# A change to a kernel

A Trainium2 kernel in raw Bass. Each change is traced through the code before it is run; then its result is given, and at the end why.

## The inputs

From the reference program:

~~~python
D_MODEL = 1024
BATCH = 1
SEQ = 256
DEPTH = 2
CHUNK = 64
QBLK = 128
N_ATTN_HEADS = 8
ATTN_HEAD_DIM = 64
N_IDX_HEADS = 8
IDX_HEAD_DIM = 64
TOPK_MAX = 256
N_GLA_HEADS = 4
GLA_HEAD_K = 64
GLA_HEAD_V = 128
GLA_GATE_RANK = 16
GLA_GATE_TAU = 16.0
D_FF = 2816
PLE_DIM = 256
EPS = 1e-6
ATTN_W = N_ATTN_HEADS * ATTN_HEAD_DIM
IDX_Q_W = N_IDX_HEADS * IDX_HEAD_DIM
GLA_K_W = N_GLA_HEADS * GLA_HEAD_K
GLA_V_W = N_GLA_HEADS * GLA_HEAD_V
SPLIT_SIZES = (ATTN_W, ATTN_W, ATTN_W, IDX_Q_W, IDX_HEAD_DIM, N_IDX_HEADS,
               GLA_K_W, GLA_K_W, GLA_V_W, GLA_V_W, GLA_GATE_RANK, D_MODEL, D_MODEL)
W_IN = 5720
kernel_name = "hybrid_dsa_gla_macaron_ple"
_drawn_inputs = setup_inputs
def setup_inputs(seed: int = 0) -> dict:
    key = jax.random.key(seed)
    ks = jax.random.split(key, 24)
    nrm = lambda k, shape, fan: jax.random.normal(k, shape, jnp.float32) * (fan ** -0.5)
    gain = lambda k, shape: 1.0 + 0.01 * jax.random.normal(k, shape, jnp.float32)
    L = DEPTH
    return {
        "x": jax.random.normal(ks[0], (BATCH, SEQ, D_MODEL), jnp.float32),
        "p": jax.random.normal(ks[1], (DEPTH, BATCH, SEQ, PLE_DIM), jnp.float32),
        "w_in": nrm(ks[2], (L, D_MODEL, W_IN), D_MODEL),
        "gla_gate_w2": nrm(ks[3], (L, GLA_GATE_RANK, GLA_K_W), GLA_GATE_RANK),
        "gla_gate_b": 0.1 * jax.random.normal(ks[4], (L, GLA_K_W), jnp.float32),
        "gla_norm": gain(ks[5], (L, GLA_HEAD_V)),
        "w_branch_a": nrm(ks[6], (L, ATTN_W, D_MODEL), ATTN_W),
        "w_branch_b": nrm(ks[7], (L, GLA_V_W, D_MODEL), GLA_V_W),
        "w_out": nrm(ks[8], (L, D_MODEL, D_MODEL), D_MODEL),
        "norm_ff1": gain(ks[9], (L, D_MODEL)),
        "norm_mix": gain(ks[10], (L, D_MODEL)),
        "norm_ff2": gain(ks[11], (L, D_MODEL)),
        "norm_ple": gain(ks[12], (L, D_MODEL)),
        "ff1_w_gate": nrm(ks[13], (L, D_MODEL, D_FF), D_MODEL),
        "ff1_w_up": nrm(ks[14], (L, D_MODEL, D_FF), D_MODEL),
        "ff1_w_down": nrm(ks[15], (L, D_FF, D_MODEL), D_FF),
        "ff2_w_gate": nrm(ks[16], (L, D_MODEL, D_FF), D_MODEL),
        "ff2_w_up": nrm(ks[17], (L, D_MODEL, D_FF), D_MODEL),
        "ff2_w_down": nrm(ks[18], (L, D_FF, D_MODEL), D_FF),
        "ple_w_proj": nrm(ks[19], (L, PLE_DIM, D_MODEL), PLE_DIM),
        "ple_w_gate": nrm(ks[20], (L, D_MODEL, D_MODEL), D_MODEL),
        "norm_final": gain(ks[21], (D_MODEL,)),
    }
def setup_inputs(seed=0):
    import zlib
    import numpy as np
    out = dict(_drawn_inputs(seed))
    spreads = {}
    factors = {'gla_gate_b': 3.043,
     'gla_norm': 8.0,
     'norm_ff1': 4.909,
     'norm_mix': 3.511,
     'norm_ff2': 8.0,
     'norm_ple': 8.0,
     'norm_final': 5.49}
    for name, (base, spread) in spreads.items():
        noise = np.random.default_rng([zlib.crc32(name.encode()), seed]).standard_normal(out[name].shape)
        drawn = base * np.exp(spread * noise) if base else spread * noise
        out[name] = __import__('jax').numpy.asarray(drawn.astype(out[name].dtype))
    for name, factor in factors.items():
        out[name] = (out[name] * factor).astype(out[name].dtype)
    return out
~~~

## The kernel

This version passes the check below. Parts that the changes do not touch are left out, as marked.

~~~python
from contextlib import ExitStack
import numpy as np
import concourse.bass as bass
from concourse import mybir
F32 = mybir.dt.float32
F32R = mybir.dt.float32r
ACT = mybir.ActivationFunctionType
ALU = mybir.AluOpType
AX_X = mybir.AxisListType.X
P = 128
EPS = 1e-6
N_FF = 11
# ... lines 13 to 17 left out
PROJ = FF2 + 3 * N_FF
PGATE = PROJ + 1
CHUNKS = PGATE + 4
# ... lines 21 to 23 left out
LAST_TILES = (5, 7)
UP_BANKS = (6, 7, 0, 1, 2, 3)
SLOTS = 3
T = 256
D = 1024
LO_PLACE = 128
MOVING_PLACE = 192
BEFORE_HB = 96
TURNS = CHUNKS // SLOTS
HEAD_WORDS = 16
# ... lines 34 to 40 stand in the diff
IW_ROW, GA_ROWS = 80, (slice(64, 80), slice(96, 112))
JOBS = ["av0", "av1", "small", "iq0", "iq1", "wi"] + [f"sc{j}" for j in range(8)] + [
    "gq", "gk", "glog0", "glog1", "aq0", "aq1", "ak0", "ak1", "gv0", "gv1", "kdT", "lg0", "lg1", "gr0", "gr1", "U0", "U1"]
for _j in range(7):
    JOBS += [f"mg{_j}", f"pT{_j}", f"lv{_j}0", f"lv{_j}1"]
# ... lines 46 to 50 left out
BANK_OF = {j: i % MIX_BANKS for i, j in enumerate(j for j in JOBS[:JOBS.index("mg0")] if j != "glog1")}
# ... lines 52 to 55 left out
INDEX_OF = {j: sum(1 for i in JOBS[:n] if BANK_OF[i] == BANK_OF[j]) for n, j in enumerate(JOBS)}
# ... lines 57 to 61 left out
FILL_OF = {j: sum(1 for i in FILLED_JOBS[:n + 1] if BANK_OF[i] == BANK_OF[j]) for n, j in enumerate(FILLED_JOBS)}
STEPS = [(qt, r, m) for qt in range(2) for m in range(2) for r in range(2)]
# ... lines 64 to 66 left out
VECTOR_STEPS, SCALAR_STEPS, POOL_STEPS = 65, 8, 14
def hybrid_trunk(nc, a, out):
    L_N = a["gla_gate_w2"].shape[0]
    with ExitStack() as ctx:
        def sb(name, shape, dt=F32):
            line = 16
            held = ctx.enter_context(nc.sbuf_tensor(name, [*shape[:-1], -(-shape[-1] // line) * line], dt))
            return held[(slice(None),) * (len(shape) - 1) + (slice(0, shape[-1]),)]
        def sem(name):
            return ctx.enter_context(nc.semaphore(name))
        psum = ctx.enter_context(nc.psum_tensor("psum", [P, 8, 512], F32))
        bank = [psum[:, b, :] for b in range(8)]
# ... lines 79 to 82 left out
        raw = sb("raw", [P, SLOTS, 2048])
        w_hi = sb("w_hi", [P, SLOTS, 2048], F32R)
        sb("before_w_lo", [P, LO_PLACE // 4])
        w_lo = sb("w_lo", [P, SLOTS, 2048], F32R)
# ... lines 87 to 94 left out
        rb = sb("rb", [P, T])
# ... lines 96 to 98 left out
        diag = total.rearrange("p (a t) -> p a t", a=2)
        ones_r = sb("ones_r", [P, P], F32R)
        ones = ones_r.bitcast(F32)
# ... lines 102 to 104 left out
        gate_sum, gate_act, up_sum, gated_up = (gates[:, 2 * i:2 * i + 2, :] for i in range(4))
# ... lines 106 to 160 left out
        final = gates[:, 8:16, :]
        last_squared = relu[:, 1, :].rearrange("p (c t) -> p c t", t=T)
# ... lines 163 to 167 left out
        def both(t):
            return t.unsqueeze(1).to_broadcast([P, 2, t.shape[-1]])
        def high(pair):
            return psum[:, pair:pair + 2, 0:T]
        landed = [sem(f"landed{s}") for s in range(SLOTS)]
        hi_ready = [sem(f"hi_ready{s}") for s in range(SLOTS)]
        lo_ready = [sem(f"lo_ready{s}") for s in range(SLOTS)]
        chunk_done = [sem(f"chunk_done{s}") for s in range(SLOTS)]
        half_landed = sem("half_landed")
        piece_hi = sem("piece_hi")
        piece_lo = sem("piece_lo")
# ... lines 179 to 189 left out
        h_hi_ready = sem("h_hi_ready")
# ... lines 191 to 198 left out
        rb_sum = sem("rb_sum")
# ... lines 200 to 208 left out
        p_lo = sem("p_lo")
        pgate_scaled = sem("pgate_scaled")
        pgate_tanh = sem("pgate_tanh")
        tile_ready = sem("tile_ready")
        tile_scaled = sem("tile_scaled")
# ... lines 214 to 219 stand in the diff
        filled = [sem(f"filled{b}") for b in range(MIX_BANKS)]
        drained = [sem(f"drained{b}") for b in range(MIX_BANKS)]
        vector_step = sem("vector_step")
        scalar_step = sem("scalar_step")
        pool_step = sem("pool_step")
# ... lines 225 to 246 left out
        stored = sem("stored")
        pe_ticks, dve_ticks, pool_ticks, sp_ticks = (sem(f"{e}_ticks") for e in ("pe", "dve", "pool", "sp"))
# ... lines 249 to 254 left out
        def turn(L, n, g=0):
# ... lines 256 to 264 left out
        def piece(i):
            return slice(512 * i, 512 * i + 512)
        block = ctx.enter_context(nc.Block())
        @block.sync
        def _(sp):
            def chunk(L, n):
                s, t = turn(L, n)
                if L or n >= SLOTS:
                    sp.wait_ge(lo_ready[s], t - 1 + START)
                    wait_stands_alone(sp, sp_ticks)
                at = L * CHUNKS + n
                sp.dma_start(raw[:, s, :], a["weights"][at]).then_inc(landed[s], 16)
            def layer(L, last):
                for n in range(SLOTS, CHUNKS if last else CHUNKS + SLOTS):
                    if n == SMALL + 6:
                        wait_drained(sp, L, "small")
                        wait_stands_alone(sp, sp_ticks)
                        sp.dma_start(ikT[64:128, 0, :], ikT[0:64, 1, :]).then_inc(keys_copied, 16)
                    chunk(L, n)
                    if n == SMALL_LOADS:
                        sp.wait_ge(h_ready, of_norm(L, 0, 4))
                        wait_stands_alone(sp, sp_ticks)
                        sp.dma_start(gains[:, 1:5, :], a["gains"][L, :, 1:5, :]).then_inc(layer_landed, 16)
                        for c in range(2):
                            sp.dma_start(w2[GA_ROWS[c], c * P:(c + 1) * P], a["gla_gate_w2"][L, :, c * P:(c + 1) * P]).then_inc(layer_landed, 16)
                        sp.dma_start(gbias[:, :], a["gla_gate_b"][L].rearrange("(c p) -> p c", p=P),
                                     allow_slow_non_contiguous=True).then_inc(layer_landed, 16)
                        sp.dma_start(gnorm[:, :], a["gla_norm"][L].rearrange("(o n) -> o n", o=1).to_broadcast([P, P])
                                     ).then_inc(layer_landed, 16)
                        if L == 0:
                            sp.dma_start(consts[:, P:], a["consts"][:, P:]).then_inc(masks_landed, 16)
                    if n == FF2 + 8:
                        sp.wait_ge(hidden_lo, L * 22 + 12)
                        wait_stands_alone(sp, sp_ticks)
                        sp.dma_start(p_in, a["p"][L]).then_inc(p_landed, 16)
            for i in range(2):
                part = slice(*X_HALVES[i])
                sp.dma_start(x_all[:, part], a["x"][:, part]).then_inc(x_landed[i], 16)
                half = slice(1024 * i, 1024 * i + 1024)
                sp.dma_start(raw[:, 0, half], a["weights"][0, :, half]).then_inc(landed[0] if i else half_landed, 16)
            chunk(0, 1)
            chunk(0, 2)
            sp.dma_start(ident, a["consts"][:, 0:P]).then_inc(const_landed, 16)
# ... lines 308 to 317 stand in the diff
                s, t = turn(L, n, g)
                pe.wait_ge(lo_ready[s], t + START)
                return s
            def three(o, lh, ll, rh, rl, start, stop):
                pe.matmul(o, lh, rh, start=start, stop=False)
                pe.matmul(o, ll, rh, start=False, stop=False)
                return pe.matmul(o, lh, rl, start=False, stop=stop)
            def by_columns(s, o, h, columns=(0, 1)):
                wh, wl = (w[:, s, :].rearrange("p (k n) -> p k n", n=256) for w in (w_hi, w_lo))
# ... lines 327 to 331 left out
            def pairs(s, first, h, c, ks):
                wh, wl = (w[:, s, :].rearrange("p (k n) -> p k n", n=256) for w in (w_hi, w_lo))
# ... lines 334 to 340 left out
            def by_tokens(s, o, h, ks, first, last, ahead=None):
                wh, wl = (w[:, s, :].rearrange("p (k n) -> p k n", n=512) for w in (w_hi, w_lo))
                for i, k in enumerate(ks):
                    if ahead is not None:
                        ahead(k)
                    for t in range(2):
                        mm = three(o(t), h[0][:, k, t * P:(t + 1) * P], h[1][:, k, t * P:(t + 1) * P],
                                   wh[:, i, :], wl[:, i, :], first and i == 0, last and i == len(ks) - 1)
                return mm.then_inc(chunk_done[s], 1)
            def token_sums(L, k, b):
                pe.wait_ge(sq_added, of_norm(L, k, 4) + START)
                for t in range(2):
                    mm = pe.matmul(bank[b][:, T + t:T + t + 1], total[:, t * P:(t + 1) * P], ones[:, 0:1], start=True, stop=True)
                mm.then_inc(sums_done, 1)
            def spread(L, k, b):
                pe.wait_ge(diag_done, L * 4 + k + 1)
# ... lines 357 to 362 stand in the diff
                          ).then_inc(rb_sum, 1)
            def ffn(L, off, f, h):
                F = L * 22 + f * 11
                k = 2 * f
                first = L == 0 and f == 0
                s = operands(L, off) if f else turn(L, off)[0]
                for m in range(4):
                    if f == 0 and m < 3:
                        pe.wait_ge(piece_lo, L * 3 + m + 1)
# ... lines 372 to 404 left out
                for c in range(N_FF):
                    s = operands(L, off + DOWN + c)
                    wh, wl = (w[:, s, :].rearrange("p (u n) -> p u n", n=256) for w in (w_hi, w_lo))
# ... lines 408 to 422 left out
            def mix(L):
# ... lines 424 to 430 left out
                def scores(qT_, kT_, name, j):
# ... lines 432 to 435 left out
                    for i in range(2):
                        for r in range(2):
                            rows = slice(64 * r, 64 * r + 64)
# ... lines 439 to 621 left out
                def branch(n, c, xh, xl, i, half):
                    s = operands(L, n + i) if half == 0 else turn(L, n + i)[0]
                    wh, wl = (w[:, s, :].rearrange("p (k n) -> p k n", n=512) for w in (w_hi, w_lo))
                    name = f"{c}{2 * i + half}"
                    wait_free(pe, L, name)
                    for cc in range(2):
                        cs = slice((2 * half + cc) * P, (2 * half + cc + 1) * P)
# ... lines 629 to 631 left out
                    if half == 0:
# ... lines 633 to 635 left out
                def first_branch():
                    s = operands(L, BRA)
                    wh, wl = (w[:, s, :].rearrange("p (k n) -> p k n", n=512) for w in (w_hi, w_lo))
                    wait_free(pe, L, "ya0")
                    wait_drained(pe, L, "mg7")
                    for k in range(4):
                        if k % 2 == 0:
                            wait_drained(pe, L, "oa3" if k else "oa2")
                        for cc in range(2):
                            cs = slice(cc * P, (cc + 1) * P)
# ... lines 646 to 655 left out
                for i in range(2):
                    for half in range(2):
                        branch(BRB, "yb", obT_hi, obT_lo, i, half)
                for i in range(4):
# ... lines 660 to 664 left out
                    if i == 0:
                        for b, (k0, ready) in enumerate(((0, 2), (4, 3), (6, 4))):
# ... lines 667 to 670 left out
                        continue
# ... lines 672 to 674 left out
            def embed(L):
                s = operands(L, PROJ)
                pe.wait_ge(p_lo, L + 1)
                wh, wl = (w[:, s, :].rearrange("p (k n) -> p k n", n=1024) for w in (w_hi, w_lo))
# ... lines 679 to 684 left out
                for i in range(4):
                    s = operands(L, PGATE + i)
# ... lines 687 to 692 left out
                    else:
                        pe.wait_ge(pgate_scaled, L * 4 + 2)
                        pairs(s, LAST_TILES[0], hA, 0, range(8)).then_inc(tile_ready, 1)
                        pairs(s, LAST_TILES[1] - 1, hA, 1, range(8)).then_inc(chunk_done[s], 1)
# ... lines 697 to 700 left out
            for _ in range(WARM):
                pe.matmul(bank[7][:, 0:P], ones[:, :], ones[:, :], start=True, stop=True)
            for L in range(L_N):
                ffn(L, FF1, 0, hB)
                mix(L)
                ffn(L, FF2, 1, hA)
# ... lines 707 to 716 stand in the diff
            spread(L_N, 0, 4)
        @block.scalar
        def _(act):
            steps = [0]
            def step(L, ins):
                ins.then_inc(scalar_step, 1)
                steps[0] += 1
                act.wait_ge(scalar_step, L * SCALAR_STEPS + steps[0])
            def split(L, n, g=0):
                s, t = turn(L, n, g)
                act.wait_ge(landed[s], t * 16)
                act.wait_ge(chunk_done[s], t - 1 + START)
                act.activation(w_hi[:, s, :], raw[:, s, :], ACT.Copy).then_inc(hi_ready[s], 1)
            def chunk_products(L, n, g=0):
                s, t = turn(L, n, g)
                act.wait_ge(chunk_done[s], t + START)
            def squares(L, k, m):
                act.wait_ge(sq_added, of_norm(L, k, m) + START)
                act.activation(squared[:, :, :], x[:, 2 * m:2 * m + 2, :], ACT.Square).then_inc(sq_done, 1)
            def take_pair(L, k, m, h, squares_too=True):
# ... lines 737 to 740 left out
                for c in (2 * m, 2 * m + 1):
                    dst = final[:, c, :] if h is None else h[0][:, c, :]
                    ins = act.activation(dst, x[:, c, :], ACT.Copy, scale=gains[:, k, c:c + 1])
                ins.then_inc(h_hi_ready, 1)
                if squares_too:
                    squares(L, k, m)
            def split_pieces(L, n):
                s, t = turn(L, n)
                act.wait_ge(landed[s], t * 16)
                act.wait_ge(chunk_done[s], t - 1 + START)
                for i in range(4):
                    act.activation(w_hi[:, s, piece(i)], raw[:, s, piece(i)], ACT.Copy).then_inc(piece_hi if i < 3 else hi_ready[s], 1)
            def take_rb(L, k, b):
                act.wait_ge(rb_sum, L * 4 + k + 1)
                act.activation(rb[:, :], bank[b][:, 0:T], ACT.Copy).then_inc(rb_ready, 1)
            def ffn(L, off, f, k, h):
                F = L * 22 + f * 11
# ... lines 758 to 763 stand in the diff
                    act.wait_ge(gate_scaled, F + g + 1)
                    act.activation(gate_act, gate_sum, ACT.Silu).then_inc(silu_done, 1)
                    if g:
                        split(L, n + 4)
                    act.wait_ge(hidden_done, F + g + 1)
                    act.activation(hid[0][:, 2 * g:2 * g + 2, :], gated_up, ACT.Copy).then_inc(hidden_hi, 1)
                for c in range(N_FF):
# ... lines 771 to 774 left out
                    if f == 1 and c == 0:
                        act.wait_ge(p_landed, (L + 1) * 16)
                        act.activation(small_hi[:, 2, :], p_in, ACT.Copy).then_inc(p_hi, 1)
            def take(L, job, dst, func=ACT.Copy, scale=1.0, n=512):
                act.activation(dst, bank[BANK_OF[job]][:, 0:n], func, scale=scale).then_inc(drained[BANK_OF[job]], 1)
            def flat(t):
                return t.rearrange("p a b -> p (a b)")
            def mix(L):
                split(L, MIX + 3)
                take_rb(L, 1, 6)
                chunk_products(L, AV + 1)
                split(L, MIX + 4)
                for t in range(2):
                    take(L, f"av{t}", v[:, t, :], scale=rstd[:, t:t + 1])
                split(L, MIX + 5)
                for i in range(2):
                    chunk_products(L, IQ + i)
# ... lines 792 to 795 left out
                act.activation(wi[:, :, :], bank[BANK_OF["wi"]][:, 0:2 * P].rearrange("p (t c) -> p t c", t=2)[:, :, IW_ROW:IW_ROW + 8], ACT.Copy,
                               scale=float(64 ** -0.5 * 8 ** -0.5)).then_inc(drained[BANK_OF["wi"]], 1)
# ... lines 798 to 814 left out
                step(L, act.activation(decay_abs, zg[:, :], ACT.Abs))
                step(L, act.activation(decay_ln, decay_abs, ACT.Exp, scale=-1.0))
                act.activation(decay_ln, decay_ln, ACT.Ln, bias=1.0).then_inc(gla_exp, 1)
                chunk_products(L, AQ)
                take(L, "aq0", flat(qT[:, 0:2, :]))
                split(L, MIX + 10)
                chunk_products(L, AQ + 1)
# ... lines 822 to 824 left out
                act.activation(qdec[:, :], bcum[:, :], ACT.Exp, scale=1.0 / 16)
                act.activation(dec[:, :], bcum[:, 63:512:64], ACT.Exp, scale=1.0 / 16).then_inc(gla_exp, 1)
                act.wait_ge(lev_dist, L * 7 + 1)
                act.activation(lev[:, :], dist[:, :], ACT.Exp, scale=-1.0 / 16).then_inc(gla_exp, 1)
# ... lines 829 to 831 left out
                chunk_products(L, GV + 1)
                for t in range(2):
                    take(L, f"gv{t}", gv[:, t, :], scale=rstd[:, t:t + 1])
# ... lines 835 to 838 left out
                def exps(j):
# ... lines 840 to 843 left out
                    for i in range(2):
                        ins = act.activation(prob[:, j % 2, i * nk:(i + 1) * nk], relu[:, j % 2, i * nk:(i + 1) * nk], ACT.Exp,
                                             scale=r_eighth[:, STEPS[j][0]:STEPS[j][0] + 1], bias=nmx[:, j % 2, i:i + 1], accum_out=psums[:, j % 2, i:i + 1])
                    ins.then_inc(prob_exp, 1)
                exps(0)
                chunk_products(L, GR + 1)
                for t in range(2):
                    act.activation(gsilu[:, t, :], bank[BANK_OF[f"gr{t}"]][:, :], ACT.Tanh, scale=r_half[:, t:t + 1]).then_inc(gr_tanh, 1)
                exps(1)
                split(L, MIX + 17)
                def round_oa(n):
                    qt, _, m = STEPS[2 * n]
                    wait_filled(act, L, f"oa{n}")
                    act.activation(oa_hi[:, 2 * m:2 * m + 2, qt * P:(qt + 1) * P],
                                   bank[BANK_OF[f"oa{n}"]][:, 0:2 * P].rearrange("p (i q) -> p i q", i=2),
                                   ACT.Copy).then_inc(oa_hi_ready, 1)
# ... lines 860 to 867 left out
                for j in range(8):
                    chunk_products(L, MGA + j)
                    if j == 7:
                        take_prob(7)
                    if j < 6:
                        act.wait_ge(lev_dist, L * 7 + 2 + j)
                        act.wait_ge(lev_ready, L * 8 + 2 + j)
                        step(L, act.activation(lev[:, :], dist[:, :], ACT.Abs))
                        act.activation(lev[:, :], lev[:, :], ACT.Exp, scale=-1.0 / 16).then_inc(gla_exp, 1)
# ... lines 877 to 881 left out
                    act.activation(gate, gate, ACT.Tanh, scale=0.5).then_inc(mix_tanh, 1)
                    if j < 7:
                        take_prob(j)
                for q in range(4):
# ... lines 886 to 889 left out
                    for pair in range(2):
                        h = 2 * pair + hh
                        ins = act.activation(go[:, t, h * P:(h + 1) * P], bank[BANK_OF[f"go{q}"]][:, pair * P:(pair + 1) * P],
                                             ACT.Square, accum_out=gss[:, 4 * t + h:4 * t + h + 1])
                    ins.then_inc(gss_done, 1)
                for t in range(2):
                    wait_filled(act, L, f"gT{t}")
                    act.activation(obT_hi[:, :, t * P:(t + 1) * P], bank[BANK_OF[f"gT{t}"]][:, :].rearrange("p (h t) -> p h t", h=4),
                                   ACT.Copy).then_inc(gT_hi_ready, 1)
                split(L, BRB + 1)
                split(L, WOUT)
                for i in range(4):
                    act.wait_ge(merged, L * 4 + i + 1)
                    act.activation(hB[0][:, 2 * i:2 * i + 2, :], gate_b[:, 2 * i:2 * i + 2, :], ACT.Copy).then_inc(merged_hi, 1)
# ... lines 904 to 910 left out
            def embed(L, last):
                split(L, PROJ + 3)
                take_rb(L, 3, 7)
                for i in range(3):
                    n = PGATE + i
                    act.wait_ge(pgate_scaled, L * 4 + i + 1)
                    act.activation(gate_act, gate_sum, ACT.Tanh, scale=0.5).then_inc(pgate_tanh, 1)
                    if n + 3 == CHUNKS and not last:
                        split_pieces(L, n + 3)
# ... lines 920 to 926 stand in the diff
                        squares(L, 4, 2)
                    act.wait_ge(x_done if c else tile_added, (L * 16 + 16) if c else (L + 1))
                    if last:
                        act.activation(last_squared[:, c, :], x[:, 6 + c, :], ACT.Square).then_inc(last_squares, 1)
                    else:
# ... lines 932 to 937 stand in the diff
                    squares(L, 4, 3)
                    split(L, PGATE + 6)
            start_counts(act, drained)
            def layer(L, last):
                ffn(L, FF1, 0, 1, hA)
                mix(L)
                ffn(L, FF2, 1, 3, hA)
                embed(L, last)
                assert steps[0] == SCALAR_STEPS, steps
                steps[0] = 0
            act.wait_ge(half_ready, 1)
            act.activation(rsum[:, 0, :], half_neg[:, 0:2], ACT.Copy)
            for i in range(2):
                act.wait_ge(x_landed[i], 16)
                for m in (2 * i, 2 * i + 1):
# ... lines 953 to 960 stand in the diff
            for i in range(4):
                act.activation(w_hi[:, 1, piece(i)], raw[:, 1, piece(i)], ACT.Copy).then_inc(next_hi if i < 3 else hi_ready[1], 1)
                if i == 1:
# ... lines 964 to 973 stand in the diff
            def step(L, ins):
                ins.then_inc(pool_step, 1)
                steps[0] += 1
                pool.wait_ge(pool_step, L * POOL_STEPS + steps[0])
            def root(L, out_, done):
                pool.tensor_tensor(out_, out_, half_neg[:, 0:out_.shape[1]], ALU.pow).then_inc(done, 1)
            def norm(L, k, pairs=4):
                for m in range(pairs):
                    pool.wait_ge(sq_done, of_norm(L, k, m + 1))
                    if m == 0:
                        pool.tensor_tensor(total[:, :], squared[:, 0, :], squared[:, 1, :], ALU.add).then_inc(sq_added, 1)
                    else:
                        pool.wait_ge(sq_added, of_norm(L, k, m) + START)
                        step(L, pool.tensor_tensor(total[:, :], total[:, :], squared[:, 0, :], ALU.add))
                        pool.tensor_tensor(total[:, :], total[:, :], squared[:, 1, :], ALU.add).then_inc(sq_added, 1)
# ... lines 989 to 991 left out
            pool.memset(ones[:, :], 1.0).then_inc(ones_ready, 1)
# ... lines 993 to 995 left out
            before = steps[0]
            def layer(L, last):
# ... lines 998 to 1000 left out
                pool.tensor_tensor(klev[:, :], gkT[:, :], lev[:, :], ALU.mult).then_inc(lev_ready, 1)
                pool.tensor_tensor(qdec[:, :], gqT[:, :], qdec[:, :], ALU.mult).then_inc(lev_ready, 1)
                for j in range(7):
                    if j < 6:
                        pool.wait_ge(gla_exp, L * 9 + 4 + j)
                        wait_filled(pool, L, f"lv{j}1" if j else "kdT")
                        pool.tensor_tensor(klev[:, :], gkT[:, :], lev[:, :], ALU.mult)
                        pool.tensor_tensor(qlev[:, :], gqT[:, :], lev[:, :], ALU.mult).then_inc(lev_ready, 1)
                    if j:
                        for hh in range(2):
# ... lines 1011 to 1014 left out
                            pool.tensor_tensor(at, at, masked[:, hh, 0:128].rearrange("p (n w) -> p n w", w=1 << j - 1), ALU.add
                                               ).then_inc(masked_added, 1)
                for t in range(2):
# ... lines 1018 to 1020 left out
                    step(L, pool.tensor_scalar(gr, gss[:, 4 * t:4 * t + 4], 1.0 / P, EPS, ALU.mult, ALU.add))
                    root(L, gr, grstd_done)
                norm(L, 2)
                norm(L, 3)
                norm(L, 4, 3 if last else 4)
                assert steps[0] == POOL_STEPS + before - last, steps
                steps[0] = before
# ... lines 1028 to 1033 stand in the diff
            def step(L, ins):
                ins.then_inc(vector_step, 1)
                steps[0] += 1
                dve.wait_ge(vector_step, L * VECTOR_STEPS + steps[0])
            def split(L, n, g=0):
                s, t = turn(L, n, g)
                dve.wait_ge(hi_ready[s], t)
                dve.tensor_tensor(w_lo[:, s, :], raw[:, s, :], w_hi[:, s, :].bitcast(F32), ALU.subtract).then_inc(lo_ready[s], 1)
            def chunk_products(L, n, g=0):
                s, t = turn(L, n, g)
                dve.wait_ge(chunk_done[s], t + START)
            def split_pieces(L, n):
                s, t = turn(L, n)
                for i in range(4):
                    if i < 3:
                        dve.wait_ge(piece_hi, (L + 1) * 3 + i + 1)
                    else:
                        dve.wait_ge(hi_ready[s], t)
                    dve.tensor_tensor(w_lo[:, s, piece(i)], raw[:, s, piece(i)], w_hi[:, s, piece(i)].bitcast(F32), ALU.subtract
                                      ).then_inc(piece_lo if i < 3 else lo_ready[s], 1)
            def next_piece(i):
                dve.tensor_tensor(w_lo[:, 1, piece(i)], raw[:, 1, piece(i)], w_hi[:, 1, piece(i)].bitcast(F32), ALU.subtract
                                  ).then_inc(next_lo if i < 3 else lo_ready[1], 1)
            def rest_pair(L, k, m, h):
                dve.wait_ge(h_hi_ready, of_norm(L, k, m + 1))
                for c in (2 * m, 2 * m + 1):
                    ins = dve.scalar_tensor_tensor(out=h[1][:, c, :], in0=x[:, c, :], scalar=gains[:, k, c:c + 1],
                                                   in1=h[0][:, c, :].bitcast(F32), op0=ALU.mult, op1=ALU.subtract)
                ins.then_inc(h_ready, 1)
            def add_half(L, m, first):
                xs = x[:, 2 * m:2 * m + 2, :]
                dve.scalar_tensor_tensor(out=xs, in0=high(first), scalar=0.5, in1=xs, op0=ALU.mult, op1=ALU.add
                                         ).then_inc(x_done, 1)
            def mean_square(L, k, b):
                dve.wait_ge(sums_done, L * 4 + k + 1)
                dve.tensor_scalar(mean[:, :], bank[b][:, T:T + 2], 1.0 / D, EPS, ALU.mult, ALU.add).then_inc(mean_done, 1)
                dve.wait_ge(rstd_done, L * 4 + k + 1)
                roots = rstd[:, :].unsqueeze(2).to_broadcast([P, 2, P])
                if L * 4 + k == L_N * 4:
                    dve.tensor_tensor(diag[:, :, :], both(ident), roots, ALU.mult).then_inc(diag_done, 1)
                    return
                dve.tensor_tensor(diag_hi[:, :, :], both(ident), roots, ALU.mult).then_inc(diag_rounded, 1)
                dve.wait_ge(diag_rounded, L * 4 + k + 1)
                for t in range(2):
                    ins = dve.scalar_tensor_tensor(out=diag_lo[:, t, :], in0=ident, scalar=rstd[:, t:t + 1],
                                                   in1=diag_hi[:, t, :].bitcast(F32), op0=ALU.mult, op1=ALU.subtract)
                ins.then_inc(diag_done, 1)
            def products(q):
                return high(2 * q) if q < 2 else tiles(UP_BANKS[(q - 2) % 6])
            def ffn(L, off, f, k, h):
                F = L * 22 + f * 11
                for g in range(N_FF):
# ... lines 1086 to 1093 left out
                    chunk_products(L, n)
                    dve.tensor_tensor(gate_sum, products(2 * g), both(rb), ALU.mult).then_inc(gate_scaled, 1)
                    if g:
                        split(L, n + 3)
                    chunk_products(L, n + 1)
                    dve.tensor_tensor(up_sum, products(2 * g + 1), both(rb), ALU.mult).then_inc(up_scaled, 1)
                    dve.wait_ge(up_scaled, F + g + 1)
                    dve.wait_ge(silu_done, F + g + 1)
                    dve.tensor_tensor(gated_up, up_sum, gate_act, ALU.mult).then_inc(hidden_done, 1)
# ... lines 1103 to 1105 left out
                    dve.tensor_tensor(hid[1][:, 2 * g:2 * g + 2, :], gated_up, hid[0][:, 2 * g:2 * g + 2, :].bitcast(F32),
                                      ALU.subtract).then_inc(hidden_lo, 1)
                for c in range(N_FF):
                    n = off + DOWN + c
                    if c in (2, 5, 8, 10):
# ... lines 1111 to 1113 left out
                        else:
                            chunk_products(L, n)
# ... lines 1116 to 1120 left out
                    if f == 1 and c == 0:
                        dve.wait_ge(p_hi, L + 1)
                        dve.tensor_tensor(small_lo[:, 2, :], p_in, small_hi[:, 2, :].bitcast(F32), ALU.subtract).then_inc(p_lo, 1)
            def tiles(b):
                return bank[b].rearrange("p (c t) -> p c t", t=T)
            def two_tiles(job):
                return tiles(BANK_OF[job])
            def take(L, job, dst):
                dve.tensor_tensor(dst, two_tiles(job), both(rb), ALU.mult).then_inc(drained[BANK_OF[job]], 1)
            def top_k(L, qt, halfway=None):
# ... lines 1131 to 1140 left out
                dve.tensor_scalar(selbias[:, qt, 0:nk], sc, -3.0e38, FAR, ALU.is_ge, ALU.mult).then_inc(selected, 1)
            def mix(L):
# ... lines 1143 to 1151 left out
                dve.tensor_tensor(ikT[:, 1, :], bank[BANK_OF[name]][:, 0:T], rb[:, :], ALU.mult).then_inc(drained[BANK_OF[name]], 1)
# ... lines 1153 to 1156 left out
                for j in range(8):
# ... lines 1158 to 1160 left out
                    for i in range(2):
# ... lines 1162 to 1166 left out
                        else:
                            ins = dve.scalar_tensor_tensor(out=sc, in0=rl, scalar=wi[:, qt, h:h + 1], in1=sc,
# ... lines 1169 to 1176 left out
                dve.scalar_tensor_tensor(out=gqT[:, :].rearrange("p (c t) -> p c t", t=T), in0=two_tiles(name), scalar=0.125, in1=both(rb),
                                         op0=ALU.mult, op1=ALU.mult).then_inc(drained[BANK_OF[name]], 1)
# ... lines 1179 to 1186 left out
                dve.tensor_tensor_scan(bcum[:, :], reset, dist[:, :], 0.0, ALU.mult, ALU.add).then_inc(gla_scan, 1)
                split(L, MIX + 10)
                dve.wait_ge(gla_scan, L + 1)
                def distance(width, at):
                    b = bcum[:, :].rearrange("p (n w) -> p n w", w=width)
                    ref = b[:, :, at:at + 1].to_broadcast([P, 512 // width, width])
                    dve.tensor_tensor(dist[:, :].rearrange("p (n w) -> p n w", w=width), b, ref, ALU.subtract).then_inc(lev_dist, 1)
# ... lines 1194 to 1206 left out
                def mask_logits(j):
# ... lines 1208 to 1219 left out
                    dve.tensor_scalar(nmx[:, j % 2, :], mx[:, j % 2, :], r_less[:, qt:qt + 1], None, ALU.mult).then_inc(logit_ready, 1)
# ... lines 1221 to 1231 left out
                for t in range(2):
                    name = f"gr{t}"
                    dve.wait_ge(gr_tanh, L * 2 + t + 1)
                    dve.scalar_tensor_tensor(out=gsilu[:, t, :], in0=gsilu[:, t, :], scalar=1.0, in1=bank[BANK_OF[name]][:, :],
                                             op0=ALU.add, op1=ALU.mult).then_inc(drained[BANK_OF[name]], 1)
                for t in range(2):
# ... lines 1238 to 1240 left out
                    dve.scalar_tensor_tensor(out=g, in0=g, scalar=r_half[:, t:t + 1], in1=gn, op0=ALU.mult, op1=ALU.mult).then_inc(gsilu_done, 1)
# ... lines 1242 to 1248 left out
                for c, u, job in [(1, u1, "U1"), (2, u0[:, 1, :, :], "U0")]:
                    for pair in range(2):
                        ins = dve.scalar_tensor_tensor(out=state[:, c, pair, :], in0=state[:, c - 1, pair, :],
# ... lines 1252 to 1255 left out
                def rest_oa(n):
# ... lines 1257 to 1259 left out
                    dve.tensor_tensor(oa_lo[at], bank[BANK_OF[f"oa{n}"]][:, 0:2 * P].rearrange("p (i q) -> p i q", i=2),
                                      oa_hi[at].bitcast(F32), ALU.subtract).then_inc(drained[BANK_OF[f"oa{n}"]], 1)
# ... lines 1262 to 1264 left out
                for j in range(8):
# ... lines 1266 to 1271 left out
                    if j < 7:
                        for hh in range(2):
# ... lines 1274 to 1281 left out
                            dve.tensor_tensor(dst.rearrange("p (q t) -> p q t", q=4),
                                              bank[BANK_OF[name]][:, 0:4 * w].rearrange("p (q t) -> p q t", q=4),
                                              mask.unsqueeze(1).to_broadcast([P, 4, w]), ALU.mult
# ... lines 1285 to 1297 left out
                for t in range(2):
                    dve.wait_ge(grstd_done, L * 2 + t + 1)
                    for hh in range(2):
                        name = f"go{2 * t + hh}"
                        for pair in range(2):
                            h = 2 * pair + hh
                            ins = dve.scalar_tensor_tensor(out=go[:, t, h * P:(h + 1) * P],
                                                           in0=bank[BANK_OF[name]][:, pair * P:(pair + 1) * P],
                                                           scalar=grstd[:, 4 * t + h:4 * t + h + 1],
                                                           in1=gsilu[:, t, h * P:(h + 1) * P], op0=ALU.mult, op1=ALU.mult)
                        ins.then_inc(drained[BANK_OF[name]], 1)
                def gate_branch(c, i, gate):
                    name = f"{c}{i}"
                    if i % 2:
                        chunk_products(L, (BRA if c == "ya" else BRB) + i // 2)
# ... lines 1313 to 1316 left out
                    dve.scalar_tensor_tensor(out=g, in0=g, scalar=1.0, in1=high(BANK_OF[name]) if name == "ya0" else two_tiles(name),
                                             op0=ALU.add, op1=ALU.mult).then_inc(drained[BANK_OF[name]], 1)
# ... lines 1319 to 1322 left out
                for t in range(2):
                    dve.wait_ge(gT_hi_ready, L * 2 + t + 1)
                    name = f"gT{t}"
                    dve.tensor_tensor(obT_lo[:, :, t * P:(t + 1) * P], bank[BANK_OF[name]][:, :].rearrange("p (h t) -> p h t", h=4),
                                      obT_hi[:, :, t * P:(t + 1) * P].bitcast(F32), ALU.subtract
# ... lines 1328 to 1332 left out
                for i in range(4):
# ... lines 1334 to 1336 left out
                    dve.tensor_tensor(flat_(gb), flat_(ga), flat_(gb), ALU.add).then_inc(merged, 1)
                    if i % 2:
                        for u in (i - 1, i):
                            dve.wait_ge(merged_hi, L * 4 + u + 1)
                            dve.tensor_tensor(hB[1][:, 2 * u:2 * u + 2, :], gate_b[:, 2 * u:2 * u + 2, :],
                                              hB[0][:, 2 * u:2 * u + 2, :].bitcast(F32), ALU.subtract).then_inc(merged_lo, 1)
                split(L, WOUT + 1)
                split(L, WOUT + 2)
                for i in range(4):
                    chunk_products(L, WOUT + i)
# ... lines 1347 to 1351 left out
            def embed(L, last):
                split(L, PROJ + 3)
                dve.wait_ge(rb_ready, L * 4 + 4)
                for i in range(3):
                    n = PGATE + i
                    chunk_products(L, n)
                    dve.tensor_tensor(gate_sum, tiles(4 + i), both(rb), ALU.mult).then_inc(pgate_scaled, 1)
                    if i and not last:
                        rest_pair(L, 4, i - 1, hB)
                    dve.wait_ge(pgate_tanh, L * 4 + i + 1)
                    step(L, dve.scalar_tensor_tensor(out=gate_act, in0=gate_act, scalar=1.0, in1=tiles(i), op0=ALU.add, op1=ALU.mult))
                    xs = x[:, 2 * i:2 * i + 2, :]
                    dve.scalar_tensor_tensor(out=xs, in0=gate_act, scalar=0.5, in1=xs, op0=ALU.mult, op1=ALU.add).then_inc(x_done, 1)
                    if n + 3 == CHUNKS and not last:
                        split_pieces(L, n + 3)
                    elif n + 3 < CHUNKS:
                        split(L, n + 3)
                def rest_tile(c):
# ... lines 1370 to 1376 stand in the diff
                        dve.wait_ge(tile_ready, L + 1)
                    dve.tensor_tensor(gate_sum[:, c, :], bank[LAST_TILES[c]][:, 0:T], rb[:, :], ALU.mult
                                      ).then_inc(pgate_scaled if c else tile_scaled, 1)
                    if not last:
                        if c:
# ... lines 1382 to 1385 left out
                    g = gate_act[:, c, :]
                    step(L, dve.scalar_tensor_tensor(out=g, in0=g, scalar=1.0, in1=tiles(3)[:, c, :], op0=ALU.add, op1=ALU.mult))
                    xs = x[:, 6 + c, :]
                    dve.scalar_tensor_tensor(out=xs, in0=gate_act[:, c, :], scalar=0.5, in1=xs, op0=ALU.mult, op1=ALU.add
                                             ).then_inc(x_done if c else tile_added, 1)
# ... lines 1391 to 1396 stand in the diff
                    for i in range(4):
                        next_piece(i)
                    split(L, PGATE + 6)
            start_counts(dve, lo_ready)
            def layer(L, last):
                ffn(L, FF1, 0, 1, hA)
# ... lines 1403 to 1409 stand in the diff
                for m in (2 * i, 2 * i + 1):
                    dve.wait_ge(h_hi_ready, of_norm(0, 0, m + 1))
                    for c in (2 * m, 2 * m + 1):
# ... lines 1413 to 1425 stand in the diff
                else:
                    dve.wait_ge(hi_ready[1], 1)
                next_piece(i)
            split(0, 2)
            for L in range(L_N - 1):
                layer(L, False)
# ... lines 1432 to 1440 stand in the diff
    s, t = np.arange(P)[:, None], np.arange(P)[None, :]
    parts = [s == t, (s % 64 == t)[:, 0:64]]
    for level in range(1, 7):
        b = 1 << level
        parts.append(((s % 64 // b == t // b) & (s % b < b // 2))[:, 0:64][:, np.arange(64) % b >= b // 2])
# ... lines 1446 to 1501 left out
~~~

## The check

Each version is built for the chip and then run in the instruction-level simulator with its race detector on. The run must end, and the outputs must be finite and agree with the reference within bounds. A version can fail by a data race, a semaphore race, a deadlock, NaN or inf, wrong values, a read of memory that it has not written, or a refusal by the build. The simulator fills memory that was never written with NaN and refuses most reads of bytes that still belong to an earlier tile.

## Change 1, to the kernel above

~~~diff
--- before.py
+++ after.py
@@ -34,7 +34,8 @@
 X_HALVES = ((0, HEAD_WORDS + 4 * T), (HEAD_WORDS + 4 * T, HEAD_WORDS + 8 * T))
 WARM = 18
 SMALL_LOADS = 8
-STORES = (slice(0, 2), slice(2, 4), slice(4, 6), slice(6, 7), slice(7, 8))
+VECTOR_ENDS = (slice(0, 2), slice(2, 4), slice(4, 6), slice(6, 7))
+POOL_END = slice(7, 8)
 assert CHUNKS % SLOTS == 0
 COL = dict(aq=0, ak=512, av=1024, iq=1536, ik=2048, iw=2112, gq=2120, gk=2376, gv=2632, gr=3144, ga=3656,
            mga=3672, mgb=4696)
@@ -214,6 +215,12 @@
         tile_tanh = sem("tile_tanh")
         tile_added = sem("tile_added")
         tile_hi = sem("tile_hi")
+        end_scaled = sem("end_scaled")
+        end_tanh = sem("end_tanh")
+        end_added = sem("end_added")
+        end_sum = sem("end_sum")
+        end_spread = sem("end_spread")
+        out_pool = sem("out_pool")
         last_squares = sem("last_squares")
         final_scaled = sem("final_scaled")
         out_ready = sem("out_ready")
@@ -308,10 +315,15 @@
             for L in range(L_N - 1):
                 layer(L, False)
             layer(L_N - 1, True)
-            for i, tiles in enumerate(STORES):
+            def store(tiles):
+                sp.dma_start(out[:, tiles, :], final[:, tiles, :]).then_inc(stored, 16)
+            for i in range(4):
                 sp.wait_ge(out_ready, i + 1)
-                sp.dma_start(out[:, tiles, :], final[:, tiles, :]).then_inc(stored, 16)
-            sp.wait_ge(stored, 16 * len(STORES))
+                store(VECTOR_ENDS[i])
+                if i == 1:
+                    sp.wait_ge(out_pool, 1)
+                    store(POOL_END)
+            sp.wait_ge(stored, 16 * 5)
         @block.tensor
         def _(pe):
             def operands(L, n, g=0):
@@ -357,6 +369,8 @@
                 if L == L_N:
                     pe.matmul(bank[b][:, 0:T], ones[:, :], diag[:, :, :].rearrange("p a t -> p (a t)"), start=True, stop=True
                               ).then_inc(rb_sum, 1)
+                    pe.matmul(bank[5][:, 0:T], ones[:, :], diag[:, :, :].rearrange("p a t -> p (a t)"), start=True, stop=True
+                              ).then_inc(end_sum, 1)
                     return
                 pe.matmul(bank[b][:, 0:T], ones_r[:, :], diag_hi[:, :, :].rearrange("p a t -> p (a t)"), start=True, stop=False)
                 pe.matmul(bank[b][:, 0:T], ones_r[:, :], diag_lo[:, :, :].rearrange("p a t -> p (a t)"), start=False, stop=True
@@ -707,10 +721,10 @@
                 embed(L)
             pe.wait_ge(sq_added, of_norm(L_N, 0, 3) + START)
             for c in range(3):
-                if c:
-                    pe.wait_ge(last_squares, c)
                 for t in range(2):
                     half = slice(t * P, (t + 1) * P)
+                    if c:
+                        pe.wait_ge(last_squares, c if c == 1 else c + t)
                     mm = pe.matmul(bank[4][:, T + t:T + t + 1], last_squared[:, c - 1, half] if c else total[:, half], ones[:, 0:1],
                                    start=c == 0 and t == 0, stop=c == 2, skip_group_check=True)
             mm.then_inc(sums_done, 1)
@@ -758,6 +772,8 @@
                 for g in range(N_FF):
                     n = off + 2 * g
                     split(L, n + 3)
+                    if n == 0 and L == 0:
+                        squares(0, 0, 3)
                     if g == 0:
                         split(L, n + 4)
                         take_rb(L, 2 * f, 4)
@@ -920,7 +936,7 @@
                     elif n + 3 < CHUNKS or not last:
                         split(L, n + 3)
                     take_pair(L, 4, i, None if last else hB, i < 2)
-                for c in range(2):
+                for c in range(1 if last else 2):
                     act.wait_ge(pgate_scaled if c else tile_scaled, (L * 4 + 4) if c else (L + 1))
                     act.activation(gate_act[:, c, :], gate_sum[:, c, :], ACT.Tanh, scale=0.5).then_inc(pgate_tanh if c else tile_tanh, 1)
                     if c == 0:
@@ -932,6 +948,14 @@
                         act.activation(hB[0][:, 6 + c, :], x[:, 6 + c, :], ACT.Copy, scale=gains[:, 4, 6 + c:7 + c]
                                        ).then_inc(h_hi_ready if c else tile_hi, 1)
                 if last:
+                    for t in range(2):
+                        half = slice(t * P, (t + 1) * P)
+                        act.wait_ge(end_scaled, t + 1)
+                        act.activation(gate_act[:, 1, half], gate_sum[:, 1, half], ACT.Tanh, scale=0.5).then_inc(end_tanh, 1)
+                    for t in range(2):
+                        half = slice(t * P, (t + 1) * P)
+                        act.wait_ge(end_added, t + 1)
+                        act.activation(last_squared[:, 1, half], x[:, 7, half], ACT.Square).then_inc(last_squares, 1)
                     for c in range(2):
                         act.activation(final[:, 6 + c, :], x[:, 6 + c, :], ACT.Copy, scale=gains[:, 4, 6 + c:7 + c]).then_inc(final_scaled, 1)
                 else:
@@ -953,8 +977,11 @@
                     for c in (2 * m, 2 * m + 1):
                         ins = act.activation(hB[0][:, c, :], x[:, c, :], ACT.Copy, scale=first_gains[:, c:c + 1])
                     ins.then_inc(h_hi_ready, 1)
-                act.wait_ge(landed[0] if i else half_landed, 16)
-                for m in (2 * i, 2 * i + 1):
+                    if i == 0 and m == 0:
+                        continue
+                    act.wait_ge(landed[0] if i else half_landed, 16)
+                    if i == 0:
+                        act.activation(w_hi[:, 0, piece(0)], raw[:, 0, piece(0)], ACT.Copy).then_inc(piece_hi, 1)
                     act.activation(w_hi[:, 0, piece(m)], raw[:, 0, piece(m)], ACT.Copy).then_inc(piece_hi if m < 3 else hi_ready[0], 1)
             squares(0, 0, 0)
             act.wait_ge(landed[1], 16)
@@ -964,10 +991,11 @@
                     squares(0, 0, 1)
             split(0, 2)
             squares(0, 0, 2)
-            squares(0, 0, 3)
             for L in range(L_N - 1):
                 layer(L, False)
             layer(L_N - 1, True)
+            act.wait_ge(end_sum, 1)
+            act.activation(rb[:, :], bank[5][:, 0:T], ACT.Copy).then_inc(end_spread, 1)
         @block.gpsimd
         def _(pool):
             steps = [0]
@@ -1028,6 +1056,9 @@
             for L in range(L_N - 1):
                 layer(L, False)
             layer(L_N - 1, True)
+            pool.wait_ge(end_spread, 1)
+            pool.wait_ge(final_scaled, 2)
+            pool.tensor_tensor(final[:, 7, :], final[:, 7, :], rb[:, :], ALU.mult).then_inc(out_pool, 1)
         @block.vector
         def _(dve):
             steps = [0]
@@ -1370,7 +1401,7 @@
                     dve.wait_ge(h_hi_ready if c else tile_hi, of_norm(L, 4, 4) if c else (L + 1))
                     return dve.scalar_tensor_tensor(out=hB[1][:, 6 + c, :], in0=x[:, 6 + c, :], scalar=gains[:, 4, 6 + c:7 + c],
                                                     in1=hB[0][:, 6 + c, :].bitcast(F32), op0=ALU.mult, op1=ALU.subtract)
-                for c in range(2):
+                for c in range(1 if last else 2):
                     if c:
                         chunk_products(L, PGATE + 3)
                     else:
@@ -1391,6 +1422,16 @@
                 if not last:
                     rest_tile(1).then_inc(h_ready, 1)
                 if last:
+                    chunk_products(L, PGATE + 3)
+                    for t in range(2):
+                        half = slice(t * P, (t + 1) * P)
+                        dve.tensor_tensor(gate_sum[:, 1, half], bank[LAST_TILES[1]][:, half], rb[:, half], ALU.mult).then_inc(end_scaled, 1)
+                    for t in range(2):
+                        half = slice(t * P, (t + 1) * P)
+                        g, xs = gate_act[:, 1, half], x[:, 7, half]
+                        dve.wait_ge(end_tanh, t + 1)
+                        step(L, dve.scalar_tensor_tensor(out=g, in0=g, scalar=1.0, in1=tiles(3)[:, 1, half], op0=ALU.add, op1=ALU.mult))
+                        dve.scalar_tensor_tensor(out=xs, in0=g, scalar=0.5, in1=xs, op0=ALU.mult, op1=ALU.add).then_inc(end_added, 1)
                     mean_square(L, 4, 4)
                 else:
                     dve.wait_ge(hi_ready[turn(L, PGATE + 5)[0]], turn(L, PGATE + 5)[1])
@@ -1403,7 +1444,7 @@
                 mix(L)
                 ffn(L, FF2, 1, 3, hA)
                 embed(L, last)
-                assert steps[0] == VECTOR_STEPS, steps
+                assert steps[0] == VECTOR_STEPS + last, steps
                 steps[0] = 0
             for i in range(2):
                 dve.wait_ge(x_landed[i], 16)
@@ -1413,13 +1454,15 @@
                         ins = dve.scalar_tensor_tensor(out=hB[1][:, c, :], in0=x[:, c, :], scalar=first_gains[:, c:c + 1],
                                                        in1=hB[0][:, c, :].bitcast(F32), op0=ALU.mult, op1=ALU.subtract)
                     ins.then_inc(h_ready, 1)
-                for m in (2 * i, 2 * i + 1):
-                    if m < 3:
-                        dve.wait_ge(piece_hi, m + 1)
-                    else:
-                        dve.wait_ge(hi_ready[0], 1)
-                    dve.tensor_tensor(w_lo[:, 0, piece(m)], raw[:, 0, piece(m)], w_hi[:, 0, piece(m)].bitcast(F32), ALU.subtract
-                                      ).then_inc(piece_lo if m < 3 else lo_ready[0], 1)
+                    if m == 0:
+                        continue
+                    for q in (0, 1) if i == 0 else (m,):
+                        if q < 3:
+                            dve.wait_ge(piece_hi, q + 1)
+                        else:
+                            dve.wait_ge(hi_ready[0], 1)
+                        dve.tensor_tensor(w_lo[:, 0, piece(q)], raw[:, 0, piece(q)], w_hi[:, 0, piece(q)].bitcast(F32), ALU.subtract
+                                          ).then_inc(piece_lo if q < 3 else lo_ready[0], 1)
             for i in range(4):
                 if i < 3:
                     dve.wait_ge(next_hi, i + 1)
@@ -1432,9 +1475,10 @@
             layer(L_N - 1, True)
             dve.wait_ge(rb_sum, L_N * 4 + 1)
             dve.wait_ge(h_hi_ready, of_norm(L_N, 0, 3))
-            dve.wait_ge(final_scaled, 2)
-            for m in STORES:
+            for m in VECTOR_ENDS:
                 n = m.stop - m.start
+                if n == 1:
+                    dve.wait_ge(final_scaled, 1)
                 dve.tensor_tensor(final[:, m, :], final[:, m, :], bank[4][:, 0:T].unsqueeze(1).to_broadcast([P, n, T]), ALU.mult
                                   ).then_inc(out_ready, 1)
 def constants():
~~~

### Trace

1. The hunks in order.
- Constants: `STORES` becomes `VECTOR_ENDS` (four slices) and `POOL_END` (7:8).
- Six new semaphores: `end_scaled`, `end_tanh`, `end_added`, `end_sum`, `end_spread`, `out_pool`.
- SP: five stores, tile 7 issued third, behind `out_pool`.
- PE `spread`: a second final matmul into bank 5, incrementing `end_sum`.
- PE final sums: `last_squares` waits move inside the `t` loop.
- ACT `ffn`: `squares(0, 0, 3)` moves behind `split(0, 3)`.
- ACT `embed`: the last layer handles tile 7 in two halves of 128 tokens.
- ACT prologue: `w_hi` pieces are interleaved with `hB`; at the end, `rb` is rewritten from bank 5.
- Pool: scales `final[:, 7, :]` by `rb`.
- DVE `embed`: half-wise tile 7, with one extra step in the count.
- DVE prologue: same interleaving as ACT. DVE end: four multiplies, with `final_scaled` waited for only on tile 6.

2. Prologue on ACT. For i=0: m=0 writes `hB[0]` columns 0,1, then `continue`. m=1 writes columns 2,3, waits `half_landed` 16, writes piece 0 (`piece_hi` 1) and piece 1 (`piece_hi` 2). Both lie in words 0:1024, the landed half. For i=1: m=2 writes columns 4,5, waits `landed[0]` 16, writes piece 2 (`piece_hi` 3). m=3 writes columns 6,7, then piece 3 with `hi_ready[0]`. All four pieces are written once.

3. Prologue on DVE. `for q in (0, 1) if i == 0 else (m,)` parses as a choice between two tuples. m=0 makes only its remainder. m=1 makes its remainder, then q=0 after `piece_hi` 1 and q=1 after 2. m=2 gives q=2 after 3; m=3 gives q=3 after `hi_ready[0]` 1. Could ACT and DVE wait on each other? ACT waits only for DMAs here, so DVE always proceeds. `piece_lo` reaches 3 and `lo_ready[0]` gets its one increment, as the PE's `piece_lo, L * 3 + m + 1` expects.

4. Moved `squares(0, 0, 3)`. The condition `n == 0 and L == 0` needs `FF1` to be 0. That constant's line is left out, but chunk 0 is the one prepared by pieces and consumed by the `f == 0` path through `turn(L, off)`, so `off` is 0 there; `FF2` is not. The call is thus made once. It waits for `sq_added` of pair 2, which Pool gives after `squares(0, 0, 2)`, before it in ACT order.

5. Can the move deadlock? It now follows `split(0, 3)`, which waits `chunk_done[0]` from chunk 0's products and the reload of slot 0, itself behind `lo_ready[0]`. If the PE's `token_sums(0, 0, 4)` stood before the end of chunk 0, a cycle would arise. The PE lines that place it are left out. ACT takes `rb` only after `split(L, n + 4)`, which needs chunk 1's products, and the printed PE start of `ffn` goes straight to chunk 0's pieces. Nothing printed puts the sums earlier, though this remains the unseen point.

6. Does DVE modify `x[:, 6:8]` before the late square reads it? The first change is `add_half`, after products scaled by `rb`. `rb` depends on `sq_added` of pair 3, hence on this square. The `squared` buffer is guarded by the same `sq_added` wait. Closed.

7. Last layer, tile 7 on DVE. After `chunk_products(L, PGATE + 3)`, DVE reads bank 7 (`LAST_TILES[1]`) and writes `gate_sum[:, 1, half]`, `end_scaled` 1 and 2. The old reader of that half was the tanh of i=2, whose `pgate_tanh` L*4+3 DVE already waited for. ACT tanh t=0 waits 1, t=1 waits 2. Could ACT overwrite `gate_act[:, 1, :]` while the i=2 update still reads it? `take_pair(L, 4, 2, ...)` comes first; its wait is in left-out lines, but it needs the `x` that update writes. Independently, `gate_act` was in use by DVE instructions ahead of a `step` for tile 6: `tile_added` comes from an instruction later on DVE's FIFO, and ACT waited for it before this tanh. The Trainium skill, in "TensorE: Matmul & The Clock Gate", calls the Vector queue strict FIFO. The `take_pair` data dependence supplies the completion too.

8. DVE then waits `end_tanh` t+1, does a stepped in-place product with bank 3 columns 256+half, and adds into `x[:, 7, half]`, `end_added` t+1. The step's wait covers the same-engine read after write that "VectorE: DVE Perf Modes" warns about. Each instruction has two SBUF tensor inputs at most, all starting at partition 0, and one PSUM input. Step count: formerly two for tiles 6 and 7; now one plus two, so 66 = `VECTOR_STEPS + last`. No later layer uses the base count.

9. Missing increments in the last layer: `pgate_scaled` L*4+4, `pgate_tanh` L*4+4, and the `x_done` of tile 7. Their printed consumers are the c=1 trips of ACT and DVE, dropped for `last`. The PE waits only for L*4+2 in its printed last trip. After the last layer the PE uses `sq_added` and `last_squares`. No printed waiter is stranded.

10. Final sums. ACT gives `last_squares` 1 for tile 6, then 2 and 3 for the halves of tile 7 after `end_added` 1 and 2. The PE: c=0 waits nothing, c=1 waits 1 twice, c=2 waits 2 for t=0 and 3 for t=1. Each half is read after it is written. `start` is only on the first matmul, so bank 4's later column T+1 overwrites on clear bits and subsequent trips add. By the rule of "PSUM — Partial Sum Buffer" that is right. `sums_done` still increments once.

11. Bank 5's new matmul. Its former content, tile 6's gate product, was read by DVE with `tile_scaled`. ACT waited for that before giving `last_squares` 1; the PE waited for it. The earlier read of `tiles(5)` finished before the PE's wait of `pgate_scaled` L*4+2. The matmul uses `diag`, ready by `diag_done`, and fp32 operands like its neighbour. While it writes bank 5, DVE may read bank 4 after `rb_sum`: a different bank. ACT reads bank 5 only after `end_sum` 1. No collision.

12. Rewriting `rb`. DVE's last reads are the two half-scalings; ACT waited for `end_scaled` 2. Tile 6's read was covered by `tile_scaled`. DVE's closing multiplies take bank 4 directly, so none reads `rb`. Pool waits `end_spread` 1 and `final_scaled` 2, then reads and writes SBUF only, legal for an engine without PSUM access.

13. Final tiles. ACT copies tile 6 (`final_scaled` 1), then tile 7 (2), on one engine in order. DVE needs tiles 0 to 5 through `h_hi_ready` and waits 1 before `slice(6, 7)`. Pool alone touches tile 7. The weaker wait is enough because the ranges are disjoint.

14. Stores. SP: `out_ready` 1 stores 0:2; 2 stores 2:4; `out_pool` 1 stores 7:8; 3 stores 4:6; 4 stores 6:7. Eight tiles are covered, five DMAs give 80 = `16 * 5`. Pool's chain does not depend on SP, so no cycle exists. Only the full total is waited for, so shared use of `stored` is unambiguous.

15. Weighing. No fault found. The riskiest new access is ACT's write of `rb` for Pool, closed by `act.wait_ge(end_scaled, t + 1)` at t=1 and `pool.wait_ge(end_spread, 1)`. The remaining uncertainty is the unseen place of the first `token_sums` against the delayed square. The forecast is a pass.

Verdict before the run: it passes the check (chance of passing: 88 in 100).

### Result

The version passed the check. It also gave the right result on a Trainium2 chip.

## Why change 1 passed

A near version failed with a data race:

~~~text
PsumBankConflict: PSUM bank conflict (core 0): DVE READ(psum) and the earlier Activation READ(psum) both use PSUM bank 4, partitions 0-31, and nothing orders them: the earlier instruction is Activation instruction #614 and engine DVE is only synchronized with Activation instructions through #611.
Prior Instruction I-12787 : ACT Activation wait:S[rb_sum]>=9 out=[dt.float32@rb_set:[[256, 128], [1, 256]]] in=[dt.float32@psum_set+2048:[[4096, 128], [1, 256]], 0, 1, 0] func=ActivationFunctionType.Copy  update:S[end_spread]++1
[cut]
~~~

From that version to this one (the hunks that bear on the fault; 3 others are left out):

~~~diff
--- before.py
+++ after.py
@@ -219,4 +219,5 @@
         end_tanh = sem("end_tanh")
         end_added = sem("end_added")
+        end_sum = sem("end_sum")
         end_spread = sem("end_spread")
         out_pool = sem("out_pool")
@@ -372,4 +370,6 @@
                     pe.matmul(bank[b][:, 0:T], ones[:, :], diag[:, :, :].rearrange("p a t -> p (a t)"), start=True, stop=True
                               ).then_inc(rb_sum, 1)
+                    pe.matmul(bank[5][:, 0:T], ones[:, :], diag[:, :, :].rearrange("p a t -> p (a t)"), start=True, stop=True
+                              ).then_inc(end_sum, 1)
                     return
                 pe.matmul(bank[b][:, 0:T], ones_r[:, :], diag_hi[:, :, :].rearrange("p a t -> p (a t)"), start=True, stop=False)
@@ -995,6 +995,6 @@
                 layer(L, False)
             layer(L_N - 1, True)
-            act.wait_ge(rb_sum, L_N * 4 + 1)
-            act.activation(rb[:, :], bank[4][:, 0:T], ACT.Copy).then_inc(end_spread, 1)
+            act.wait_ge(end_sum, 1)
+            act.activation(rb[:, :], bank[5][:, 0:T], ACT.Copy).then_inc(end_spread, 1)
         @block.gpsimd
         def _(pool):
@@ -1479,4 +1478,6 @@
             for m in VECTOR_ENDS:
                 n = m.stop - m.start
+                if n == 1:
+                    dve.wait_ge(final_scaled, 1)
                 dve.tensor_tensor(final[:, m, :], final[:, m, :], bank[4][:, 0:T].unsqueeze(1).to_broadcast([P, n, T]), ALU.mult
                                   ).then_inc(out_ready, 1)
~~~

The most fragile place is the end, where ACT and DVE both need the column-broadcast rstd. DVE multiplies `final` by `bank[4][:, 0:T]` after `rb_sum`, while ACT copies the same values to `rb` for Pool, which cannot read PSUM. Nothing orders these two reads. The version keeps them in different banks: PE repeats the matmul into `bank[5][:, 0:T]` with `end_sum`, and ACT reads bank 5 after `act.wait_ge(end_sum, 1)`.

The near version had ACT wait `rb_sum` at 9, which is `L_N * 4 + 1` for two layers, and read `bank[4][:, 0:T]`. The message names that ACT read (offset 2048, four banks of 512) and a DVE read of bank 4, with DVE synchronized only through ACT #611 while the copy is #614. The message does not print the DVE instruction; it is likely one of the closing multiplies.

The deciding rule is on the PSUM skill page: two engines on one bank and quadrant collide, reads against reads included. The message applies the same rule. Bank 5 is free by then: its last reader, the tile 6 scaling, increments `tile_scaled`, ACT waits for it before `last_squares`, and PE waits for `last_squares` before its sums of tiles 6 and 7, which precede the bank 5 matmul.

The trace in hindsight. The forecast was right. Step 11 decided it: it put the DVE read on bank 4 and the ACT read on bank 5 after `end_sum`, and showed bank 5 drained. Step 15 ranked the `rb` rewrite as riskiest; the near run shows that the source bank of that copy was the delicate part.

Step 4 inferred `FF1`, whose line is left out. Step 5 rested on left-out PE lines for the place of the first `token_sums`; the pass settles that no deadlock arises there. Step 7 leaned on a wait inside `take_pair` that is left out, and the simulator run reported no race there.

To carry over. When another engine is given its own copy of a PSUM value at the kernel's end, list every engine that reads that bank and what orders them; two unordered reads by ACT and DVE of one bank and quadrant already conflict, so order them or give each a separate, drained bank.
